# A change to a kernel

A Trainium2 kernel in Tile. Each change is traced through the code before it is run; then its result is given, and at the end why.

## The inputs

From the reference program:

~~~python
D_MODEL = 1024
BATCH = 1
SEQ = 256
DEPTH = 2
HEAD_DIM = 64
ATTN_WIDTH = D_MODEL
N_Q_HEADS = ATTN_WIDTH // HEAD_DIM
N_KV_HEADS = N_Q_HEADS // 4
Q_PER_KV = N_Q_HEADS // N_KV_HEADS
KV_WIDTH = N_KV_HEADS * HEAD_DIM
WINDOW = 128
ATTN_BLOCK = 128
D_INNER = D_MODEL
SSM_HEAD_DIM = 64
N_SSM_HEADS = D_INNER // SSM_HEAD_DIM
N_SSM_GROUPS = 2
SSM_HEADS_PER_GROUP = N_SSM_HEADS // N_SSM_GROUPS
D_STATE = 128
CONV_WIDTH = 4
CHUNK = 128
CONV_CH = D_INNER + 2 * N_SSM_GROUPS * D_STATE
MIX_WIDTH = ATTN_WIDTH + D_INNER
IN_SPLITS = tuple(int(s) for s in np.cumsum([ATTN_WIDTH, KV_WIDTH, KV_WIDTH, ATTN_WIDTH, D_INNER, CONV_CH]))
IN_WIDTH = IN_SPLITS[-1] + N_SSM_HEADS
DEEPNORM_ALPHA = (2.0 * DEPTH) ** 0.25
DEEPNORM_BETA = (8.0 * DEPTH) ** -0.25
LN_EPS = 1e-5
RMS_EPS = 1e-5
DEPTH_2 = 1
GRID_W = 64
EPS = 1e-6
D_CONV = 1024
CONV_WIDTH_2 = 3
N_HEADS = 8
N_KV_HEADS_2 = 2
HEAD_DIM_2 = 128
AXIS_DIM = HEAD_DIM_2 // 2
ROPE_THETA = 10000.0
Q_BLOCK = 128
def setup_inputs(seed=0):
    out = dict(first_inputs(seed))
    for name, value in second_inputs(seed + 1).items():
        if name != "x":
            out[name + "_2"] = value
    for name, value in third_inputs(seed + 2).items():
        if name != "x":
            out[name + "_3"] = value
    return out
def setup_inputs(seed=0):
    import zlib
    import numpy as np
    out = dict(_drawn_inputs(seed))
    spreads = {}
    factors = {'conv_b': 3.544,
     'ssm_norm_w': 3.882,
     'sinks': 4.005,
     'q_norm_g_2': 8.0,
     'k_norm_g_2': 8.0,
     'b_ada_3': 7.264,
     'norm_w_3': 7.271,
     'q_lora_norm_w_3': 8.0,
     'kv_lora_norm_w_3': 8.0,
     'w_uq_3': 3.139,
     'qn_nope_a_3': 8.0,
     'qn_rope_a_3': 8.0,
     'kn_nope_a_3': 8.0,
     'kn_rope_a_3': 8.0,
     'qn_b_3': 8.0,
     'kn_b_3': 8.0}
    for name, (base, spread) in spreads.items():
        noise = np.random.default_rng([zlib.crc32(name.encode()), seed]).standard_normal(out[name].shape)
        drawn = base * np.exp(spread * noise) if base else spread * noise
        out[name] = __import__('jax').numpy.asarray(drawn.astype(out[name].dtype))
    for name, factor in factors.items():
        out[name] = (out[name] * factor).astype(out[name].dtype)
    return out
~~~

## The kernel

This version passes the check below. Parts that the changes do not touch are left out, as marked.

~~~python
import math
from contextlib import ExitStack
from itertools import chain, cycle, islice, zip_longest
import numpy as np
import concourse.bass as bass
import concourse.tile as tile
from concourse import mybir
F32 = mybir.dt.float32
F32R = mybir.dt.float32r
I32 = mybir.dt.int32
AF = mybir.ActivationFunctionType
ALU = mybir.AluOpType
AX = mybir.AxisListType.X
PSUM = bass.MemoryType.PSUM
P = 128
T = 256
D = 1024
NT = T // P
NK = D // P
ALPHA = 4.0 ** 0.25
NEG = 1.0e30
GR = 2048
def _perm_attn():
    cols = []
    for gp in range(2):
        for i in range(4):
            for p in range(2):
                h = 4 * (2 * gp + p) + i
                cols += range(64 * h, 64 * h + 64)
    return np.array(cols)
PERM_ATTN = _perm_attn()
PERM_ROPE = np.concatenate([np.arange(0, 128, 2), np.arange(1, 128, 2)])
class Packer:
    def __init__(self):
        self.parts, self.off, self.kt, self.at = [], {}, {}, 0
# ... lines 36 to 49 left out
    def array(self):
        return np.concatenate(self.parts)
class Cols:
    def __init__(self):
        self.parts, self.off, self.n = [], {}, 0
    def add(self, name, v):
        v = np.asarray(v)
        a = v.reshape(-1, P).T
        self.off[name] = (self.n, a.shape[1])
        self.parts.append(a)
        self.n += a.shape[1]
    def array(self):
        return np.ascontiguousarray(np.concatenate(self.parts, axis=1))
class Rows:
    def __init__(self):
        self.parts, self.off, self.n = [], {}, 0
    def add(self, name, v):
        v = np.asarray(v).reshape(-1)
        self.off[name] = (self.n, v.size)
        self.parts.append(v)
        self.n += v.size
    def array(self):
        return np.ascontiguousarray(np.concatenate(self.parts or [np.zeros(1, np.float32)]))[None, :]
def consts():
    f = np.float32
    i = np.arange(P)
    c = Cols()
    c.parts.append(np.eye(P, dtype=f)); c.off["ident"] = (c.n, P); c.n += P
# ... lines 78 to 85 left out
    c.parts.append(np.tile(np.arange(32, dtype=f), (P, 1))); c.off["iota"] = (c.n, 32); c.n += 32
# ... lines 87 to 90 left out
def pack_block1(L, a):
    f = lambda n: np.asarray(a[n])
    w_in, w_out = f("w_in"), f("w_out")
    for l in range(2):
        w = w_in[l]
        q, k, v, za, zs, xbc, dt = np.split(w, np.cumsum([1024, 256, 256, 1024, 1024, 1536]), axis=1)
        L.pk.add(f"q{l}", q[:, PERM_ATTN], 8, 256)
        L.pk.add(f"k{l}", k, 8, 256)
        L.pk.add(f"v{l}", np.concatenate([v, dt], axis=1), 3, 272)
        L.pk.add(f"bc{l}", xbc[:, 1024:], 8, 256)
        L.pk.add(f"xs{l}", xbc[:, :1024], 8, 256)
# ... lines 102 to 117 left out
def pack_block2(L, a):
    f = lambda n: np.asarray(a[n + "_2"])[0]
    w = f("w_in")
    cb, cc, cx, q, k, v, gc, ga = np.split(w, np.cumsum([1024, 1024, 1024, 1024, 256, 256, 1024]), axis=1)
    hp = lambda m: m.reshape(m.shape[0], -1, P)[:, :, PERM_ROPE].reshape(m.shape[0], -1)
    L.pk.add("mq", hp(q), 8, 256)
    L.pk.add("mkv", np.concatenate([hp(k), v], axis=1), 4, 512)
    for i in range(4):
        s = slice(256 * i, 256 * i + 256)
        L.pk.add(f"mcc{i}", cc[:, s], 8, 256)
        L.pk.add(f"mcx{i}", cx[:, s], 8, 256)
        L.pk.add(f"mcb{i}", cb[:, s], 8, 256)
    L.pk.add("mgc", gc, 8, 256)
    L.pk.add("mga", ga, 8, 256)
    L.pk.add("mco", f("w_conv_out"), 8, 256)
    L.pk.add("mao", f("w_attn_out"), 8, 256)
    L.pk.add("mo", f("w_o"), 2, 1024)
    L.cols.add("n1g", f("norm1_g"))
    L.cols.add("n2g", f("norm2_g"))
# ... lines 137 to 148 left out
    tab = np.concatenate([rot, np.tile(np.cos(ang), (2, 1)), np.tile(np.sin(ang), (2, 1))], axis=1)
# ... lines 150 to 153 left out
    w2 = f("w2").reshape(16, 2, 2, 4, P, D).transpose(0, 3, 1, 4, 2, 5)
    wm = np.empty((16, 24, P, GR), np.float32)
    wm[:, 0:16:2] = w1.reshape(16, 8, P, GR)
    wm[:, 1:16:2] = w3.reshape(16, 8, P, GR)
    wm[:, 16:] = w2.reshape(16, 8, P, GR)
    L.big["wm"] = wm
def pack_block3(L, a):
    f = lambda n: np.asarray(a[n + "_3"])
    w = f("w_in")[0]
    cq, ckv, kr, ga, qb, kb, vb, fb, gb, ma, mb = np.split(
        w, np.cumsum([384, 256, 32, 512, 512, 512, 512, 8, 512, 1024]), axis=1)
    L.pk.add("ada", f("w_ada")[0], 4, 512)
    L.pk.add("kvf", np.concatenate([kr, fb, kb, vb], axis=1), 4, 356)
    L.pk.add("lora", np.concatenate([cq, ckv], axis=1), 8, 256)
    L.pk.add("ga3", ga, 8, 256)
    L.pk.add("qb", qb, 8, 256)
    L.pk.add("gb3", gb, 8, 256)
    L.pk.add("ma3", ma, 8, 256)
    L.pk.add("mb3", mb, 8, 256)
    L.pk.add("uq", f("w_uq")[0], 3, 512)
    L.pk.add("ukv", f("w_ukv")[0], 2, 512)
    L.pk.add("bra", f("w_branch_a")[0], 4, 512)
    L.pk.add("brb", f("w_branch_b")[0], 4, 512)
    L.pk.add("out3", f("w_out")[0], 2, 1024)
    one = np.ones(64, np.float32)
    L.cols.add("nw3", f("norm_w")[0])
    L.cols.add("qlw", f("q_lora_norm_w")[0])
    L.cols.add("kvlw", f("kv_lora_norm_w")[0])
    L.cols.add("qnb", np.tile(f("qn_b")[0], 2))
    L.cols.add("knb", np.tile(f("kn_b")[0], 2))
# ... lines 184 to 186 left out
    L.rows.add("bf", f("b_f")[0])
    L.rows.add("qnr", f("qn_rope_a")[0])
    L.rows.add("knr", f("kn_rope_a")[0])
    L.big["bada"] = np.ascontiguousarray(f("b_ada")[0].reshape(6, 512))
    L.big["posn"] = np.ascontiguousarray(f("positions")[0].reshape(NT, P).T)
    i = np.arange(P)
    j = np.arange(2 * P)
    z = np.float32(0)
    q = np.concatenate([np.where(i[None, :] // 64 <= i[:, None] // 64, z, np.float32(-NEG)),
                        np.where(j[None, :] // 64 <= (i[:, None] + P) // 64, z, np.float32(-NEG)),
                        np.where(i[None, :] <= i[:, None], z, np.float32(NEG)),
                        np.where(j[None, :] <= i[:, None] + P, z, np.float32(NEG))], axis=1)
    L.big["mask3"] = np.ascontiguousarray(q.astype(np.float32))
    sel = np.zeros((P, P), np.float32)
    sel[[0, 1, 32, 64, 96]] = 1.0
    half = np.zeros((P, 2), np.float32)
    half[:64, 0] = 1.0
    half[64:, 1] = 1.0
    inv = np.float32(10000.0) ** (-np.arange(0, 32, 2, dtype=np.float32) / np.float32(32))
    L.big["ada_c"] = np.ascontiguousarray(np.concatenate([sel, half, np.tile(inv, (P, 1))], axis=1).astype(np.float32))
class Net:
    def __init__(self, tc, L, ap, ctx, tags, raw_bufs=4, half_bufs=3, ahead=2):
        self.tc, self.nc, self.L, self.ap = tc, tc.nc, L, ap
        self.const = ctx.enter_context(tc.tile_pool(name="const", bufs=1))
        self.act = ctx.enter_context(tc.tile_pool(name="act", bufs=1))
        self.ps = ctx.enter_context(tc.tile_pool(name="ps", bufs=1, space=PSUM))
        self.tags, self.raw_bufs, self.half_bufs, self.ahead = tags, raw_bufs, half_bufs, ahead
        self.stream = "n"
        self.back = iter(())
        self.extra = {}
        self.lagn = 2
        self.moe_stream([], ["raw"])
        nc = self.nc
        n = L.cst.n
        self.cst = self.const.tile([P, n], F32, name="cst")
        self.colt = self.const.tile([P, L.cols.n], F32, name="colt")
        nr = max(1, L.rows.n)
        self.rowt = self.const.tile([P, nr], F32, name="rowt")
        self.ident = self.c("ident")
        self.ones = self.c("ones")
    def consts(self):
        nc, ap = self.nc, self.ap
        nc.sync.dma_start(self.cst, ap["cst"])
        nc.sync.dma_start(self.colt, ap["cols"])
        nc.sync.dma_start(self.rowt, ap["rows"].to_broadcast([P, self.rowt.shape[1]]))
    def cut(self, t, shape):
        n = int(np.prod(shape[1:]))
        t = t[:, :n]
        if len(shape) == 3:
            t = t.rearrange("p (a b) -> p a b", a=shape[1])
        elif len(shape) == 4:
            t = t.rearrange("p (a b c) -> p a b c", a=shape[1], b=shape[2])
        return t
    def sm(self, shape, name, dt=F32):
        n = int(np.prod(shape[1:]))
        for size, bufs in ((16, 12), (64, 10 if self.stream == "s" else 4), (160, 1)):
            if n <= size:
                return self.cut(self.act.tile([P, size], dt, name=name, tag=f"{self.stream}{size}", bufs=bufs), shape)
        raise ValueError(shape)
    def tl(self, tag, shape, name, dt=F32):
        size, bufs = self.tags[tag]
        return self.cut(self.act.tile([P, size], dt, name=name, tag=tag, bufs=bufs), shape)
    def a8(self, name, tag, dt=F32):
        return self.slot(tag, name, dt)
    def c(self, name):
        o, n = self.L.cst.off[name]
        return self.cst[:, o:o + n]
    def col(self, name):
        o, n = self.L.cols.off[name]
        return self.colt[:, o:o + n]
    def row(self, name):
        o, n = self.L.rows.off[name]
        return self.rowt[:, o:o + n]
    def mm(self, name="mm"):
        return self.ps.tile([P, 512], F32, name=name, tag="mm", bufs=3)
    def aux(self, name="aux"):
        return self.ps.tile([P, 512], F32, name=name, tag="aux", bufs=3)
    def po(self, name="o"):
        return self.ps.tile([P, 512], F32, name=name, tag="o", bufs=2)
    def slot(self, tag, name, dt=F32):
        bufs = {"raw": self.raw_bufs, "half": self.half_bufs}.get(tag, 1)
        return self.act.tile([P, GR], dt, name=name, tag=tag, bufs=bufs)
    def raw(self, off, n):
        t = self.slot("raw", "raw")
        src = bass.AP(tensor=self.ap["wd"].tensor, offset=self.ap["wd"].offset + off, ap=[[n, P], [1, n]])
        self.nc.sync.dma_start(t[:, :n], src)
        return t
    def plan(self, names):
        self.todo = self.halves(names)
        self.order = []
    def halves(self, names):
        nc = self.nc
        for name in names:
            extra = list(self.extra.get(name, ()))
            left = self.count(name)
            for off, k0, nk, c0, ncol in self.L.pk.off[name]:
                t = self.raw(off, nk * ncol)
                step = GR // 2 // ncol
                for s0 in range(0, nk, step):
                    s1 = min(nk, s0 + step)
                    n = (s1 - s0) * ncol
                    w = self.slot(extra.pop() if left <= len(extra) else "half", "whl", F32R)
                    left -= 1
                    hi, lo = w[:, :n], w[:, GR // 2:GR // 2 + n]
                    src = t[:, s0 * ncol:s1 * ncol]
                    nc.scalar.activation(hi, src, AF.Copy)
                    nc.vector.tensor_tensor(lo, src, hi.bitcast(F32), op=ALU.subtract)
                    v = lambda x: x.rearrange("p (k c) -> p k c", k=s1 - s0)
                    yield name, (k0 + s0, s1 - s0, c0, ncol, v(hi), v(lo))
    def prepare(self, n):
        for _ in range(n):
            nxt = next(self.todo, None)
            if nxt is not None:
                self.order.append(nxt)
    def count(self, name):
        return sum(-(-nk // (GR // 2 // ncol)) for _, _, nk, _, ncol in self.L.pk.off[name])
    def weights(self, name):
        for _ in range(self.count(name)):
            self.prepare(self.ahead + 1 - len(self.order))
            got, item = self.order.pop(0)
            assert got == name, (got, name)
            yield item
            next(self.back, None)
    def dense_f(self, name, x, evict, side=iter(()), every=1):
        nc = self.nc
# ... lines 312 to 314 left out
        for i, (k0, nk, c0, ncol, wh, wl) in enumerate(self.weights(name)):
# ... lines 316 to 332 left out
            if (i + 1) % every == 0:
                next(side, None)
    def dense_t(self, name, x, nkt, evict, head=0, tail=0, done=None, side=iter(())):
        ps = {}
        parts = []
        total = self.count(name)
        for i, part in enumerate(self.weights(name)):
            parts.append(part)
            next(side, None)
            if i + 1 < head or total - tail < i + 1 < total:
                continue
            if len(parts) == 1:
                self.rows_part(parts, range(NT), x, nkt, evict, ps)
            else:
                for t in range(NT):
                    self.rows_part(parts, (t,), x, nkt, evict, ps)
                    if done and i + 1 == total:
                        done(t)
            parts = []
    def rows_part(self, parts, tiles, x, nkt, evict, ps):
        nc = self.nc
        for k0, nk, c0, ncol, wh, wl in parts:
            step = min(512, ncol)
            for kk in range(nk):
                kt = k0 + kk
                xh, xl = x(kt)
                for t in tiles:
                    ts = slice(t * P, t * P + P)
                    for j in range(0, ncol, step):
# ... lines 362 to 366 left out
                        js = slice(j, j + n)
                        first, last = kt == 0, kt == nkt - 1
                        nc.tensor.matmul(o, xh[:, ts], wh[:, kk, js], start=first, stop=False, skip_group_check=True)
                        nc.tensor.matmul(o, xh[:, ts], wl[:, kk, js], start=False, stop=False, skip_group_check=True)
                        nc.tensor.matmul(o, xl[:, ts], wh[:, kk, js], start=False, stop=last, skip_group_check=True)
                        if last:
                            evict(o, t, c, n)
    def both(self, *gens):
        for _ in zip_longest(*gens):
            yield
    def lag(self, n):
        work, now = [], [0]
        def push(f):
            work.append((now[0] + n, f))
        def steps():
            while True:
                now[0] += 1
                while work and work[0][0] <= now[0]:
                    work.pop(0)[1]()
                yield
        def flush():
            while work:
                work.pop(0)[1]()
        return push, steps(), flush
    def drain(self, gen):
        for _ in gen:
            pass
    def kt(self, t):
        return t.rearrange("p (k t) -> p k t", t=T)
    def rstd(self, v, shape, name):
        V = self.nc.vector
        y = self.sm(shape, name + "y")
        t = self.sm(shape, name + "t")
        V.tensor_scalar(t.bitcast(I32), v.bitcast(I32), 1, None, op0=ALU.logical_shift_right)
        V.tensor_scalar(y.bitcast(I32), t.bitcast(I32), -1.0, float(0x5F3759DF), op0=ALU.mult, op1=ALU.add)
        for _ in range(3):
            V.tensor_tensor(t, y, y, op=ALU.mult)
            V.scalar_tensor_tensor(t, t, -0.5, v, op0=ALU.mult, op1=ALU.mult)
            V.scalar_tensor_tensor(y, t, 1.5, y, op0=ALU.add, op1=ALU.mult)
        return y
# ... lines 407 to 419 left out
    def cols_of(self, rows, evict):
        for k in range(0, NK, 4):
            pv = self.aux().rearrange("p (j q) -> p j q", j=4)
            for j in range(4):
                self.nc.tensor.transpose(pv[:, j], rows[:, (k + j) * P:(k + j + 1) * P], self.ident)
            evict(pv, k)
    def x_tile(self, rows, t, x, gain, bias=None):
        nc, V = self.nc, self.nc.vector
        xh, xl = x
        ts = slice(t * P, t * P + P)
        def ev(pv, k):
            y = None if bias is None else self.tl("ev", [P, 4, P], "xy")
            for j in range(4):
                f = k + j
                g = gain[:, f:f + 1]
                if bias is None:
                    nc.scalar.activation(xh[:, f, ts], pv[:, j], AF.Copy, scale=g)
                    V.scalar_tensor_tensor(xl[:, f, ts], pv[:, j], g, xh[:, f, ts].bitcast(F32), op0=ALU.mult,
                                           op1=ALU.subtract)
                else:
                    V.tensor_scalar(y[:, j], pv[:, j], g, bias[:, f:f + 1], op0=ALU.mult, op1=ALU.add)
            if bias is not None:
                self.split(xh[:, k:k + 4, ts], xl[:, k:k + 4, ts], y)
        self.cols_of(rows, ev)
    def new_x(self):
        return self.kt(self.a8("xh", "X", F32R)), self.kt(self.a8("xl", "Y", F32R))
    def rms_tile(self, rows, u):
        nc, V = self.nc, self.nc.vector
        ss = self.sm([P, 1], "rmss")
        nc.scalar.activation(u, rows, AF.Square, accum_out=ss)
        V.tensor_scalar(ss, ss, 1.0 / D, 1e-6, op0=ALU.mult, op1=ALU.add)
        V.tensor_scalar(u, rows, self.rstd(ss, [P, 1], "rms"), None, op0=ALU.mult)
    def split(self, hi, lo, src, eng=None):
        self.nc.scalar.activation(hi, src, AF.Copy)
        (eng or self.nc.vector).tensor_tensor(lo, src, hi.bitcast(F32), op=ALU.subtract)
    def silu2(self, dst, src, z):
        self.nc.scalar.activation(src, z, AF.Tanh, scale=0.5)
        self.nc.vector.scalar_tensor_tensor(dst, src, 1.0, z, op0=ALU.add, op1=ALU.mult)
    def layer1(self, l, h, x, pre, nxt):
        nc = self.nc
        V = nc.vector
        col, row = self.col, self.row
        S2 = [P, 2, T]
        xk = lambda kt: (x[0][:, kt], x[1][:, kt])
        vt = self.tl("vt", S2, "vt")
        dtr = self.sm([P, NT, 16], "dtr")
        def ev_v(ps, t, c0, n):
            nc.scalar.activation(vt[:, t], ps[:, 0:256], AF.Copy)
            V.tensor_tensor(dtr[:, t], ps[:, 256:272], row(f"dtb{l}"), op=ALU.add)
# ... lines 469 to 511 left out
        def ev_o(ps, t, c0, n):
            V.scalar_tensor_tensor(h[:, t, c0:c0 + n], h[:, t, c0:c0 + n], ALPHA, ps, op0=ALU.mult, op1=ALU.add)
        xo = lambda kt: (sh[:, kt], sl[:, kt]) if kt < 8 else (ah[:, kt - 8], al[:, kt - 8])
        def done(t):
            self.stream = "n"
            st = self.sm([P, 2, 6], "bnst")
            mv = self.sm([P, 2], "bnmv")
            ve = self.sm([P, 1], "bnve")
            for j in range(2):
                V.bn_stats(st[:, j], h[:, t, j * 512:(j + 1) * 512])
            V.bn_aggr(mv, st)
            V.tensor_scalar(ve, mv[:, 1:2], 1e-5, None, op0=ALU.add)
            rs = self.rstd(ve, [P, 1], "ln")
            V.tensor_scalar(h[:, t], h[:, t], mv[:, 0:1], rs, op0=ALU.subtract, op1=ALU.mult)
            nxt(t)
        pre()
        self.dense_t(f"wo{l}", xo, 16, ev_o, tail=self.half_bufs + len(self.extra.get(f"wo{l}", ())), done=done)
    def attention1(self, l, qT, kT, vt, oT):
# ... lines 530 to 535 left out
        KS = ((0, slice(0, 128)), (1, slice(128, 384)))
# ... lines 537 to 632 left out
    def ssd_decays(self, acs, bcT, M4, Cs):
        nc, V = self.nc, self.nc.vector
        U = self.c("U")
# ... lines 636 to 643 left out
        for hq in range(4):
            M = M4[hq // 2][:, hq % 2]
# ... lines 646 to 661 left out
    def ssd(self, l, steps, M4, Cs, xsT, bcT):
# ... lines 663 to 689 left out
        for hq in range(4):
            M = M4[hq // 2][:, hq % 2]
# ... lines 692 to 735 left out
    def block1(self, h):
# ... lines 737 to 745 left out
        for l in range(2):
# ... lines 747 to 751 left out
            def pre():
                for i in range(2):
                    gb.append(self.tl("b4", [P, D], "gb"))
                    nc.gpsimd.dma_start(gb[i], self.ap["lngb"][l:l + 1, i * D:(i + 1) * D].to_broadcast([P, D]))
                new.append(self.new_x())
            def nxt(t):
                if l == 0:
                    self.x_tile(h[:, t], t, new[0], self.col("lng0"), self.col("lnb0"))
                E = nc.gpsimd if l == 0 else V
                E.tensor_tensor(h[:, t], h[:, t], gb[0], op=ALU.mult)
                E.tensor_tensor(h[:, t], h[:, t], gb[1], op=ALU.add)
                if l == 1:
                    u = self.tl("s4", [P, D], "un")
                    self.rms_tile(h[:, t], u)
                    self.x_tile(u, t, new[0], self.col("n1g"))
            self.layer1(l, h, x, pre, nxt)
            x = new[0]
        return x
    def mixer(self, h, x, done):
        nc, V = self.nc, self.nc.vector
        col = self.col
# ... lines 773 to 780 left out
        def rope(dst, src):
            ps = self.aux()
            nc.tensor.matmul(ps, rot, src, start=True, stop=True)
            r = self.tl("at", S2, "rp")
            V.tensor_tensor(r, ps.rearrange("p (m t) -> p m t", m=2), sinT[:, None, :].to_broadcast(S2), op=ALU.mult)
            V.tensor_tensor(dst, src, cosT[:, None, :].to_broadcast(S2), op=ALU.mult)
            V.tensor_tensor(dst, dst, r, op=ALU.add)
        def ev_kv(ps, t, c0, n):
            nc.scalar.activation(kr[:, t], ps[:, 0:256], AF.Copy)
            nc.scalar.activation(vt[:, t], ps[:, 256:512], AF.Copy)
# ... lines 791 to 816 left out
            def rest():
                for j in range(2):
                    for t in range(NT):
                        c = 8 * t + m + j
                        nc.tensor.matmul(pq[:, c:c + 1], sq[:, j, t * P:t * P + P], self.ones[:, 0:1], start=True,
                                         stop=True)
                rope(qT[:, m:m + 2], q1)
# ... lines 824 to 840 left out
            def ev_cc(ps, m):
                nc.scalar.activation(cc, ps, AF.Copy)
            def ev_cx(ps, m):
                V.memset(u[:, :, 0:1], 0.0)
                V.memset(u[:, :, T + 1:T + 2], 0.0)
                V.tensor_tensor(u[:, :, 1:T + 1], ps, cc, op=ALU.mult)
                for j in range(2):
                    f = m0 + j
                    w = [col(f"mcw{k}")[:, f:f + 1] for k in range(3)]
                    V.tensor_scalar(acc[:, j], u[:, j, 1:T + 1], w[1], None, op0=ALU.mult)
                    V.scalar_tensor_tensor(acc[:, j], u[:, j, 0:T], w[0], acc[:, j], op0=ALU.mult, op1=ALU.add)
                    V.scalar_tensor_tensor(acc[:, j], u[:, j, 2:T + 2], w[2], acc[:, j], op0=ALU.mult, op1=ALU.add)
            def ev_cb(ps, m):
                V.tensor_tensor(acc, ps, acc, op=ALU.mult)
                self.split(ch[:, m0:m0 + 2], cl[:, m0:m0 + 2], acc)
# ... lines 856 to 863 left out
        self.dense_f("mco", (ch, cl), lambda ps, m: V.scalar_tensor_tensor(gc[:, m:m + 2], gc[:, m:m + 2], 1.0, ps,
                                                                           op0=ALU.add, op1=ALU.mult))
        self.fetch(2)
        def ev_ao(ps, m):
            ms = slice(m, m + 2)
            V.scalar_tensor_tensor(ga[:, ms], ga[:, ms], 1.0, ps, op0=ALU.add, op1=ALU.mult)
            V.tensor_tensor(gc[:, ms], gc[:, ms], ga[:, ms], op=ALU.add)
            nc.scalar.activation(mh[:, ms], gc[:, ms], AF.Copy, scale=0.5)
            V.scalar_tensor_tensor(ml[:, ms], gc[:, ms], 0.5, mh[:, ms].bitcast(F32), op0=ALU.mult, op1=ALU.subtract)
        self.dense_f("mao", (ah, al), ev_ao)
        self.fetch(4)
        self.dense_t("mo", lambda kt: (mh[:, kt], ml[:, kt]), NK,
                     lambda ps, t, c0, n: V.tensor_tensor(h[:, t, c0:c0 + n], h[:, t, c0:c0 + n], ps, op=ALU.add),
                     tail=self.half_bufs, done=done)
    def attention2(self, qT, kT, vt, sc, ah, al):
        nc, V = self.nc, self.nc.vector
# ... lines 880 to 915 left out
    def first_max(self, x, mx, shape, name):
        V = self.nc.vector
        n = shape[2]
        iota = self.c("iota")[:, None, :n].to_broadcast(shape)
        c = self.sm(shape, name + "c")
        i = self.sm(shape[:2], name + "i")
        V.tensor_tensor(c, x, mx[:, :, None].to_broadcast(shape), op=ALU.is_lt)
        V.scalar_tensor_tensor(c, c, 64.0, iota, op0=ALU.mult, op1=ALU.add)
        V.tensor_reduce(i, c, axis=AX, op=ALU.min)
        V.tensor_tensor(c, iota, i[:, :, None].to_broadcast(shape), op=ALU.is_equal)
        return c
    def route_start(self):
        wr = self.tl("bcT", [P, NK, 72], "wr")
        self.nc.gpsimd.dma_start(wr, self.ap["wr"])
        return wr, self.tl("at", [P, NT, 72], "lg")
    def route_tile(self, u, t, wr, lg):
        nc = self.nc
        pl = self.aux("pl")
        def ev(pv, k):
            y = self.tl("ev", [P, 4, P], "uT")
            for j in range(4):
                f = k + j
                nc.scalar.activation(y[:, j], pv[:, j], AF.Copy, scale=self.col("n2g")[:, f:f + 1])
                nc.tensor.matmul(pl[:, :72], y[:, j], wr[:, f], start=f == 0, stop=f == NK - 1)
        self.cols_of(u, ev)
        nc.vector.tensor_copy(lg[:, t], pl[:, :72])
    def route(self, lg):
        nc, V = self.nc, self.nc.vector
        self.stream = "s"
        s8 = [P, NT, 8]
        b8 = lambda x: x[:, :, None].to_broadcast(s8)
        gl = lg[:, :, 0:8]
        gm = self.sm([P, NT], "gm")
        V.tensor_reduce(gm, gl, axis=AX, op=ALU.max)
# ... lines 950 to 958 left out
        for t in range(NT):
            V.tensor_tensor(e4[:, t], lg[:, t, 8:72].rearrange("p (g e) -> p g e", g=8),
                            og[:, t, :, None].to_broadcast([P, 8, 8]), op=ALU.mult)
            V.tensor_reduce(sel[:, t], e4[:, t].rearrange("p g e -> p e g"), axis=AX, op=ALU.add)
# ... lines 963 to 983 left out
        A = self.tl("at", [P, NT, 64], "A")
        Wt = self.const.tile([P, NT, 64], F32, name="Wt")
# ... lines 986 to 996 left out
        pos = self.const.tile([P, NT, 64], F32, name="pos")
# ... lines 998 to 1002 left out
    def moe_group(self, u, pos4, w4, load, h, ytag="s4", done=None):
        nc, V = self.nc, self.nc.vector
        S = self.tl("ev", [P, NT, 4, 32], "S")
        W = self.tl("ev", [P, NT, 4, 32], "W")
# ... lines 1007 to 1029 left out
        for k in range(NK):
            for w, ps in ((0, p1), (1, p3)):
                raw = [x.rearrange("p (e f) -> p e f", e=2) for x in load(2 * k + w)]
                for e in range(4):
                    es = slice(32 * e, 32 * e + 32)
                    nc.tensor.matmul(ps[es], xg[:, k, es], raw[e // 2][:, e % 2], start=k == 0, stop=k == NK - 1, tile_position=(0, 32 * e))
        hs = self.tl("at", [P, 512], "hs")
        nc.scalar.activation(hs, p1, AF.Silu)
# ... lines 1038 to 1043 left out
        py = [self.po("py0"), self.po("py1")]
        for f in range(4):
            for q in range(2):
                raw = load(16 + 2 * f + q)
                for j in range(2):
                    e = 2 * q + j
                    es = slice(32 * e, 32 * e + 32)
                    for n in range(2):
                        nc.tensor.matmul(py[n][es], hT[:, f, es], raw[j][:, n * 512:(n + 1) * 512], start=f == 0,
                                         stop=f == 3, tile_position=(0, 32 * e))
        y = self.tl(ytag, [P, D], "y")
        for n in range(2):
            nc.scalar.activation(y[:, n * 512:(n + 1) * 512], py[n], AF.Copy)
        for t in range(NT):
            for n in range(2):
                ps = self.aux()
                ns = slice(n * 512, (n + 1) * 512)
                nc.tensor.matmul(ps, wt[:, t * P:(t + 1) * P], y[:, ns], start=True, stop=True)
                V.tensor_tensor(h[:, t, ns], h[:, t, ns], ps, op=ALU.add)
            if done:
                done(t)
    def moe_stream(self, early, ring):
        self.wm_slots = chain(early, cycle(ring))
        self.wm = []
    def fetch(self, n):
        for _ in range(n):
            g, j = divmod(len(self.wm), 24)
            t = self.slot(next(self.wm_slots), "wm")
            self.nc.sync.dma_start(t, self.ap["wm"][g, j])
            self.wm.append((t[:, :GR // 2], t[:, GR // 2:]))
    def moe_block(self, h, u, lg, done):
        pos, Wt, cnt = self.route(lg)
        self.moe_rest(u, pos, Wt, cnt, h)
        def load(g):
            def f(j):
                self.fetch(24 * g + j + 1 - len(self.wm))
                return self.wm[24 * g + j]
            return f
        for g in range(16):
            es = slice(4 * g, 4 * g + 4)
            self.stream = "n"
            self.moe_group(u, pos[:, :, es], Wt[:, :, es], load(g), h, done=done if g == 15 else None)
    def moe_rest(self, u, pos, Wt, cnt, h):
        nc, V, tc = self.nc, self.nc.vector, self.tc
        th = self.sm([P, 8], "th")
        V.tensor_scalar(th, self.c("iota")[:, 0:8], 32.0, 32.0, op0=ALU.mult, op1=ALU.add)
        V.tensor_scalar(th, th, cnt, None, op0=ALU.is_lt)
        n = self.sm([P, 1], "nr")
        V.tensor_reduce(n, th, axis=AX, op=ALU.add)
        ni = self.const.tile([P, 1], I32, name="ni")
        V.tensor_copy(ni, n)
        rounds = nc.values_load(ni[0:1, 0:1], min_val=0, max_val=7)
        pos2 = self.const.tile([P, NT, 64], F32, name="pos2")
        V.tensor_scalar(pos2, pos, -32.0, None, op0=ALU.add)
        with tc.For_i(0, rounds, 1):
            with tc.For_i(0, 16, 1) as g:
                def load(j):
                    src = self.ap["wm"][bass.ds(g, 1), j].rearrange("o p n -> (o p) n")
                    t = [self.tl("s4", [P, GR // 2], "wm") for _ in range(2)]
                    for i in range(2):
                        nc.sync.dma_start(t[i], src[:, i * (GR // 2):(i + 1) * (GR // 2)])
                    return t
                es = bass.ds(g * 4, 4)
                p4 = self.sm([P, NT, 4], "p4")
                w4 = self.sm([P, NT, 4], "w4")
                V.tensor_copy(p4, pos2[:, :, es])
                V.tensor_copy(w4, Wt[:, :, es])
                self.moe_group(u, p4, w4, load, h, "b4")
            V.tensor_scalar(pos2, pos2, -32.0, None, op0=ALU.add)
    def ada(self):
        nc, V = self.nc, self.nc.vector
        ac = self.const.tile([P, P + 2 + 16], F32, name="ada_c")
        nc.gpsimd.dma_start(ac, self.ap["ada_c"])
        sel, self.half, self.inv3 = ac[:, 0:P], ac[:, P:P + 2], ac[:, P + 2:P + 18]
        cT = self.col("c3")
        adac = self.const.tile([P, 16], F32, name="adac")
        self.gate3 = self.const.tile([P, D], F32, name="gate3")
        self.shift3 = adac[:, 0:8]
        self.wsc3 = self.const.tile([P, 8], F32, name="wsc3")
        for n in range(6):
            ps = self.mm()
            for k0 in range(2):
                off, _, nk, _, ncol = self.L.pk.off["ada"][2 * n + k0]
                raw = self.raw(off, GR).rearrange("p (k c) -> p k c", k=4)
                yield
                for j in range(4):
                    nc.tensor.matmul(ps[32 * j:32 * j + 32], cT[:, 4 * k0 + j:4 * k0 + j + 1].to_broadcast([P, 32]), raw[:, j],
                                     start=k0 == 0, stop=k0 == 1, tile_position=(0, 32 * j))
                yield
# ... lines 1133 to 1145 left out
    def tables3(self):
# ... lines 1147 to 1162 left out
        self.cs3 = self.const.tile([P, NT, 32], F32, name="cos3")
        self.sn3 = self.const.tile([P, NT, 32], F32, name="sin3")
# ... lines 1165 to 1180 left out
    def head_rstd(self, x, sq, n, name):
        nc, V = self.nc, self.nc.vector
        a, b = x.shape[1], x.shape[2]
        nc.scalar.activation(sq, x, AF.Square)
        ss = self.sm([P, a, b], name + "ss")
        V.tensor_reduce(ss, sq, axis=AX, op=ALU.add)
        V.tensor_scalar(ss, ss, 1.0 / n, 1e-6, op0=ALU.mult, op1=ALU.add)
        return self.rstd(ss, [P, a, b], name)
    def rotate3(self, dst, x, tmp, heads):
        V = self.nc.vector
        sh, s2 = [P, NT, heads, 32], [P, NT, heads, 16]
        cs, sn = self.cs3[:, :, None, :], self.sn3[:, :, None, :]
        V.tensor_tensor(tmp[:, :, :, 0:16], x[:, :, :, 16:32], sn[:, :, :, 0:16].to_broadcast(s2), op=ALU.mult)
        V.tensor_tensor(tmp[:, :, :, 16:32], x[:, :, :, 0:16], sn[:, :, :, 16:32].to_broadcast(s2), op=ALU.mult)
        V.tensor_tensor(x, x, cs.to_broadcast(sh), op=ALU.mult)
        if list(dst.shape) == sh:
            V.tensor_tensor(dst, x, tmp, op=ALU.add)
        else:
            V.tensor_tensor(x, x, tmp, op=ALU.add)
            V.tensor_copy(dst, x.to_broadcast(list(dst.shape)))
    def attend3(self, kind, qT, kT, v, gate2, yh, yl, mask, qsc=None, cum=None):
        nc, V = self.nc, self.nc.vector
        S = {}
        KS = ((0, slice(0, P)), (1, slice(P, 3 * P)))
# ... lines 1205 to 1265 left out
    def block3(self, h, x, out):
        nc, V = self.nc, self.nc.vector
        col, row = self.col, self.row
        S2 = [P, 2, T]
        xk = lambda kt: (x[0][:, kt], x[1][:, kt])
        masks = {}
        for i, (kind, tag) in enumerate((("a", "kT"), ("b", "vt"))):
# ... lines 1273 to 1277 left out
        def ev_kvf(ps, t, c0, n):
            for dst, a, b in ((krf, 0, 40), (kb, 40, 552), (vb, 552, 1064)):
                lo, hi = max(a, c0), min(b, c0 + n)
                if lo < hi:
                    nc.scalar.activation(dst[:, t, lo - a:hi - a], ps[:, lo - c0:hi - c0], AF.Copy)
        self.dense_t("kvf", xk, NK, ev_kvf, head=4)
        q8, kv8 = self.a8("qkb", "A4"), self.a8("g3", "A5")
        qbT, kbT = (q8[:, 1024 * i:1024 * i + 1024].rearrange("p (m t) -> p m t", m=4) for i in range(2))
# ... lines 1286 to 1288 left out
        def ev_qb(ps, m):
            sq = self.tl("ev", S2, "sqq")
            nc.scalar.activation(sq, ps, AF.Square)
            nc.scalar.activation(qbT[:, m:m + 2], ps, AF.Copy, scale=col("qnb"))
            def rest():
                for j in range(2):
                    for t in range(NT):
                        c = 8 * t + 2 * (m + j)
                        nc.tensor.matmul(pq[:, c:c + 2], sq[:, j, t * P:t * P + P], self.half, start=True, stop=True)
            push(rest)
        self.dense_f("qb", x, ev_qb, steps)
        lh, ll, lq = self.kt(self.a8("lh", "A0", F32R)), self.kt(self.a8("ll", "A1", F32R)), self.kt(self.a8("lq", "A2"))
        def ev_lora(ps, m):
            for j in range(ps.shape[1]):
                f = m + j
                g = col("qlw")[:, f:f + 1] if f < 3 else col("kvlw")[:, f - 3:f - 2]
                nc.scalar.activation(lq[:, f], ps[:, j], AF.Square)
                nc.scalar.activation(lh[:, f], ps[:, j], AF.Copy, scale=g)
                V.scalar_tensor_tensor(ll[:, f], ps[:, j], g, lh[:, f].bitcast(F32), op0=ALU.mult, op1=ALU.subtract)
        fox = self.fox_start(krf, kb, kbT, pq)
        self.dense_f("lora", x, ev_lora, self.both(islice(steps, 2), fox))
        flush()
        self.stream = "n"
# ... lines 1312 to 1322 left out
        self.drain(fox)
        for n, g in (("gb3", gb), ("ga3", ga)):
            self.dense_f(n, x, lambda ps, m, g=g: self.silu2(g[:, m:m + 2], self.tl("ev", S2, "zth"), ps))
        qsc, cum = self.fox
        y8 = self.a8("yb", "A6", F32R)
# ... lines 1328 to 1332 left out
        def ev_uq(ps, t, c0, n):
            nc.scalar.activation(qa[:, t].rearrange("p h d -> p (h d)")[:, c0:c0 + n], ps, AF.Copy, scale=lr[:, t:t + 1])
        def ev_ukv(ps, t, c0, n):
            pv = ps.rearrange("p (h d) -> p h d", d=P)
            h0 = c0 // P
            nc.scalar.activation(ka[:, t, h0:h0 + 4, 0:64], pv[:, :, 0:64], AF.Copy, scale=lr[:, 2 + t:3 + t])
            nc.scalar.activation(va[:, t, 64 * h0:64 * h0 + 256].rearrange("p (h d) -> p h d", d=64), pv[:, :, 64:P],
                                 AF.Copy, scale=lr[:, 2 + t:3 + t])
        self.dense_t("uq", lambda kt: (lh[:, kt], ll[:, kt]), 3, ev_uq, side=side)
        self.dense_t("ukv", lambda kt: (lh[:, 3 + kt], ll[:, 3 + kt]), 2, ev_ukv, side=side)
        qaT, kaT = self.kt(self.a8("qaT", "A0")), self.kt(self.a8("kaT", "A1"))
        ya = [None, None]
        side = chain(side, self.mla_start(qa, ka, krf, qaT, kaT))
        mb = self.kt(self.a8("mb", "A3"))
        self.dense_f("mb3", x, lambda ps, m: nc.scalar.activation(mb[:, m:m + 2], ps, AF.Tanh, scale=0.5), side)
        self.drain(side)
        ma = self.kt(self.a8("ma", "A2"))
        y8 = self.a8("ya", "A4", F32R)
        ya = [y8[:, 1024 * i:1024 * i + 1024].rearrange("p (m t) -> p m t", m=4) for i in range(2)]
        side = self.attend3("a", qaT, kaT, va, ga, *ya, masks["a"])
        self.dense_f("ma3", x, lambda ps, m: nc.scalar.activation(ma[:, m:m + 2], ps, AF.Tanh, scale=0.5), side)
        self.dense_f("brb", yb, lambda ps, m: V.scalar_tensor_tensor(mb[:, m:m + 2], mb[:, m:m + 2], 1.0, ps, op0=ALU.add,
                                                                     op1=ALU.mult), side)
        self.drain(side)
        mh, ml = self.kt(self.a8("mh", "X", F32R)), self.kt(self.a8("ml", "Y", F32R))
        def ev_a(ps, m):
            ms = slice(m, m + 2)
            V.scalar_tensor_tensor(ma[:, ms], ma[:, ms], 1.0, ps, op0=ALU.add, op1=ALU.mult)
            V.tensor_tensor(ma[:, ms], ma[:, ms], mb[:, ms], op=ALU.add)
            nc.scalar.activation(mh[:, ms], ma[:, ms], AF.Copy, scale=0.5)
            V.scalar_tensor_tensor(ml[:, ms], ma[:, ms], 0.5, mh[:, ms].bitcast(F32), op0=ALU.mult, op1=ALU.subtract)
        self.dense_f("bra", ya, ev_a)
        def ev_o(ps, t, c0, n):
            y = self.tl("ev", [P, 512], "yo")
            V.tensor_tensor(y, ps, self.gate3[:, c0:c0 + n], op=ALU.mult)
            V.tensor_tensor(h[:, t, c0:c0 + n], h[:, t, c0:c0 + n], y, op=ALU.add)
            nc.sync.dma_start(out[:, t, c0:c0 + n], h[:, t, c0:c0 + n])
        self.dense_t("out3", lambda kt: (mh[:, kt], ml[:, kt]), NK, ev_o)
    def fox_start(self, krf, kb, kbT, pq):
        nc, V = self.nc, self.nc.vector
# ... lines 1373 to 1389 left out
        U = self.c("U")
# ... lines 1391 to 1433 left out
        yield
        for xa, dst, g in ((qa, qaT, "q96"), (ka, kaT, "k96")):
            for hd in range(0, 8, 2):
                pv = self.aux().rearrange("p (m t) -> p m t", m=2)
                for j in range(2):
                    for t in range(NT):
                        nc.tensor.transpose(pv[:96, j, t * P:t * P + P], xa[:, t, hd + j], self.ident)
                nc.scalar.activation(dst[:96, hd:hd + 2], pv[:96], AF.Copy, scale=col(g)[:96])
                if hd % 4:
                    yield
def make_layout(a, blocks=(1, 2, 3)):
    L = Layout()
    L.pk, L.cols, L.rows, L.cst, L.big = Packer(), Cols(), Rows(), consts(), {}
    if 1 in blocks:
        x = np.asarray(a["x"])[0]
        L.big["xT"] = np.ascontiguousarray(x.T.reshape(NK, P, T).transpose(1, 0, 2))
        L.big["x"] = np.ascontiguousarray(x.reshape(NT, P, D).transpose(1, 0, 2))
        pack_block1(L, a)
    if 2 in blocks:
        pack_block2(L, a)
    if 3 in blocks:
        pack_block3(L, a)
    arrays = {"wd": L.pk.array(), "cols": L.cols.array(), "rows": L.rows.array(), "cst": L.cst.array(), **L.big}
    return L, arrays
TAGS = dict(kT=(512, 1), vt=(512, 1), bcT=(1024, 1), ev=(520, 6), at=(512, 6), b4=(1024, 2), s4=(1536, 2))
EXTRA = dict(wo0=("A1", "A2", "A5"), wo1=("A1", "A2", "A5"), mkv=("A0",), kvf=("A1",))
DENSE = ([f"{n}{l}" for l in range(2) for n in ("v", "bc", "xs", "k", "q", "zs", "za", "wo")]
         + ["mkv", "mq"] + [f"{n}{i}" for i in range(4) for n in ("mcc", "mcx", "mcb")] + ["mgc", "mga", "mco", "mao", "mo"]
         + ["kvf", "qb", "lora", "gb3", "ga3", "uq", "ukv", "mb3", "ma3", "brb", "bra", "out3"])
EARLY = ["A5", "A6", "A4", "A3", "A1", "A0", "half", "half", "half", "A2", "X", "raw", "raw", "raw", "raw"]
def build(tc, L, ap, out):
    with ExitStack() as ctx:
        net = Net(tc, L, ap, ctx, TAGS)
        net.extra = EXTRA
        h = net.const.tile([P, NT, D], F32, name="hres")
        net.plan(DENSE)
        x = net.block1(h)
        net.back = net.ada()
        u8 = []
        def to_route(t):
            if t == 0:
                u = net.a8("un", "Y")
                u8.extend([u[:, :D], u[:, D:]])
                u8.extend(net.route_start())
            net.rms_tile(h[:, t], u8[t])
            net.route_tile(u8[t], t, *u8[2:])
        net.moe_stream(EARLY, EARLY)
        net.mixer(h, x, to_route)
        net.drain(net.back)
        net.fetch(len(EARLY) - 6 - 4)
        net.tables3()
        x3 = []
        def to_x3(t):
            if t == 0:
                x3.extend(net.new_x())
            u = net.tl("s4", [P, D], "un")
            net.rms_tile(h[:, t], u)
            net.x_tile(u, t, x3, net.wsc3, net.shift3)
        net.moe_block(h, u8[:2], u8[3], to_x3)
        net.block3(h, x3, out)
def kernel(**inputs):
    import concourse.bacc as bacc
    from concourse.bass_utils import run_bass_kernel_spmd
    L, arrays = make_layout(inputs)
    nc = bacc.Bacc("TRN2", target_bir_lowering=False, num_devices=1)
    ap, feed = {}, {}
    for n, v in arrays.items():
        feed[f"in_{n}_dram"] = v
        ap[n] = nc.dram_tensor(f"in_{n}_dram", v.shape, mybir.dt.from_np(v.dtype), kind="ExternalInput").ap()
    out = nc.dram_tensor("out_0_dram", (P, NT, D), F32, kind="ExternalOutput").ap()
    with tile.TileContext(nc) as tc:
        build(tc, L, ap, out)
    r = run_bass_kernel_spmd(nc, [feed], core_ids=[0])
    y = np.asarray(r.results[0]["out_0_dram"])
    return np.ascontiguousarray(y.transpose(1, 0, 2)).reshape(1, T, D)
~~~

## The check

Each version is built for the chip and then run in the instruction-level simulator with its race detector on. The run must end, and the outputs must be finite and agree with the reference within bounds. A version can fail by a data race, a semaphore race, a deadlock, NaN or inf, wrong values, a read of memory that it has not written, or a refusal by the build. The simulator fills memory that was never written with NaN and refuses most reads of bytes that still belong to an earlier tile. Tile gives a tile its slot at its first write; tiles of one tag take their slots in the order in which the code first writes them, while other ready work may be reordered; a deadlock over slots is found when the kernel is built. The race detector takes semaphore waits and drains, with what follows from them, as order. Queue order serves between TensorE's matmuls and transposes, except in the row-tile case below; on another engine it does not order a compute instruction's write after an earlier compute instruction's read, whatever the distance. It also counts as data races, when nothing orders them, two engines on one PSUM bank and 32-partition quadrant, reads included; two matmuls from different row tiles of one tiling mode into one bank and quadrant; and two Pool instructions in which different Q7 cores both read or both write the same 16 partitions, the cores being counted from each operand's start partition. A wait on an engine's compute instruction covers its earlier compute instructions. Most reads of SBUF or PSUM bytes last written under another tensor's name are refused, padding included.

## Change 1, to the kernel above

~~~diff
--- before.py
+++ after.py
@@ -211,6 +211,7 @@
         self.act = ctx.enter_context(tc.tile_pool(name="act", bufs=1))
         self.ps = ctx.enter_context(tc.tile_pool(name="ps", bufs=1, space=PSUM))
         self.tags, self.raw_bufs, self.half_bufs, self.ahead = tags, raw_bufs, half_bufs, ahead
+        self.rings = {n: cycle([f"{n}{i}" for i in range(m)]) for n, m in (("raw", raw_bufs), ("half", half_bufs))}
         self.stream = "n"
         self.back = iter(())
         self.extra = {}
@@ -264,8 +265,9 @@
     def po(self, name="o"):
         return self.ps.tile([P, 512], F32, name=name, tag="o", bufs=2)
     def slot(self, tag, name, dt=F32):
-        bufs = {"raw": self.raw_bufs, "half": self.half_bufs}.get(tag, 1)
-        return self.act.tile([P, GR], dt, name=name, tag=tag, bufs=bufs)
+        if tag in self.rings:
+            tag = next(self.rings[tag])
+        return self.act.tile([P, GR], dt, name=name, tag=tag, bufs=1)
     def raw(self, off, n):
         t = self.slot("raw", "raw")
         src = bass.AP(tensor=self.ap["wd"].tensor, offset=self.ap["wd"].offset + off, ap=[[n, P], [1, n]])
@@ -1071,12 +1073,14 @@
             t = self.slot(next(self.wm_slots), "wm")
             self.nc.sync.dma_start(t, self.ap["wm"][g, j])
             self.wm.append((t[:, :GR // 2], t[:, GR // 2:]))
-    def moe_block(self, h, u, lg, done):
+    def moe_block(self, h, u, lg, done, last=lambda: None):
         pos, Wt, cnt = self.route(lg)
         self.moe_rest(u, pos, Wt, cnt, h)
         def load(g):
             def f(j):
                 self.fetch(24 * g + j + 1 - len(self.wm))
+                if 24 * g + j == 383:
+                    last()
                 return self.wm[24 * g + j]
             return f
         for g in range(16):
@@ -1458,8 +1462,8 @@
 TAGS = dict(kT=(512, 1), vt=(512, 1), bcT=(1024, 1), ev=(520, 6), at=(512, 6), b4=(1024, 2), s4=(1536, 2))
 EXTRA = dict(wo0=("A1", "A2", "A5"), wo1=("A1", "A2", "A5"), mkv=("A0",), kvf=("A1",))
 DENSE = ([f"{n}{l}" for l in range(2) for n in ("v", "bc", "xs", "k", "q", "zs", "za", "wo")]
-         + ["mkv", "mq"] + [f"{n}{i}" for i in range(4) for n in ("mcc", "mcx", "mcb")] + ["mgc", "mga", "mco", "mao", "mo"]
-         + ["kvf", "qb", "lora", "gb3", "ga3", "uq", "ukv", "mb3", "ma3", "brb", "bra", "out3"])
+         + ["mkv", "mq"] + [f"{n}{i}" for i in range(4) for n in ("mcc", "mcx", "mcb")] + ["mgc", "mga", "mco", "mao", "mo"])
+DENSE3 = (["kvf", "qb", "lora", "gb3", "ga3", "uq", "ukv", "mb3", "ma3", "brb", "bra", "out3"])
 EARLY = ["A5", "A6", "A4", "A3", "A1", "A0", "half", "half", "half", "A2", "X", "raw", "raw", "raw", "raw"]
 def build(tc, L, ap, out):
     with ExitStack() as ctx:
@@ -1489,7 +1493,7 @@
             u = net.tl("s4", [P, D], "un")
             net.rms_tile(h[:, t], u)
             net.x_tile(u, t, x3, net.wsc3, net.shift3)
-        net.moe_block(h, u8[:2], u8[3], to_x3)
+        net.moe_block(h, u8[:2], u8[3], to_x3, lambda: net.plan(DENSE3) or net.prepare(3))
         net.block3(h, x3, out)
 def kernel(**inputs):
     import concourse.bacc as bacc
~~~

### Trace

**1. Hunks in order.**
- `Net.__init__`: adds `self.rings`, two cycles of names: `raw0..raw3`, `half0..half2`.
- `slot`: a "raw" or "half" request takes the next name in its cycle. Every tile made here is [128, 2048] with `bufs=1`. Pools "raw" x4 and "half" x3 become seven one-slot tags.
- `moe_block`: new argument `last`, called inside `f(j)` when `24*g+j == 383`, after `fetch` and before the return.
- `DENSE` is cut after "mo"; `DENSE3` holds the block 3 names.
- `build`: passes a lambda that runs `plan(DENSE3)` and then `prepare(3)`.

**2. Construction.** `self.rings` is set before `self.moe_stream([], ["raw"])`, and that call makes no tile. `raw_bufs=4` and `half_bufs=3` are assigned just above. No attribute in the printed code is named `rings`; `ada` sets `self.half`, which is another name. The tag strings meet none of X, Y, A0..A6, ev, at, b4, s4, n16, s64.

**3. Space.** Before: 4 + 3 slots of 2048*4 = 8192 bytes per partition. After: seven tags of 8192 bytes each. Growth is nil.

**4. Does fixed rotation stall where any free slot served?** It would if one ring tile stayed alive while the ring came round to it and its reader needed the newcomer. Halves: `weights` keeps `ahead+1 = 3` items and pops in order, so tiles are consumed first in, first out. First trips take half0, half1, half2; item 3 takes half0, coded after item 0 is popped. In a middle trip item n takes half(n mod 3) when `EXTRA` has not intervened; an `EXTRA` pop does not advance the ring, and FIFO remains.

**5. The tails.** `wo` has tail 3+3 = 6: three ring halves, then extras popped as A5, A2, A1. The next name's prepared halves are coded before the held parts are read, and need the oldest held part's slot. The held matmuls read only weights already written and `xo`, never the next name's halves. All three half slots were occupied there before too, and the oldest part is the first released. No cycle arises.

**6. Raws.** `halves` retains one raw until its second half is made. `ada` takes a raw, yields once, then runs its matmuls. Between that load and its readers at most one `prepare` trip occurs, making at most one raw at these steps. Ring distance is 4, so nothing is lapped. Lines of `block1`, `mixer` and `ada` are left out, so another `slot` caller there cannot be examined.

**7. End of `mo`.** It has 8 k-tiles of width 1024, `step = 1024//1024 = 1`, hence 8 halves. After the eighth, `next(self.todo, None)` gives None and `prepare` appends nothing. With `order` at 3, 2, 1 the last pops still succeed and match "mo". The tail holds three halves in three tags. `order` is then empty, so the reset in `plan` discards no item.

**8. Prefetch after the mixer.** Printed fetches are 2 and 4, then `15-6-4 = 5`: three halves, A2, X. The three half tiles take three distinct tags, each after the `mo` part that held it. Previously two kvf halves occupied that ring through the MoE phase; now none do. The loops in `moe_rest` use `tl("s4")`, `tl("b4")` and others, no ring tag, so they cannot disturb the rings.

**9. Where does the hook fire?** Group 15 calls `load(16+2f+q)`; f=3, q=1 gives j=23 and 360+23 = 383, exactly once. The inner `load(j)` of `moe_rest` is a different function. `plan` returns None, so `or` goes on to `prepare(3)`.

**10. Which slots does `prepare(3)` touch?** 381 mod 15 = 6, so stream tiles 381, 382, 383 are the three "half" entries, in tags h, h+1, h+2. The new halves take h, h+1, h+2 again. kvf has ncol 356, `step = 1024//356 = 2`, two halves per four-k raw, so two raws are drawn. Raws 371..374 were the last in the raw ring and are j=11..14, already read. Halves h and h+1 replace tiles whose matmuls precede in code.

**11. Third half: does it overwrite tile 383 before it is read?** Its first write, `nc.scalar.activation(hi, src, AF.Copy)`, is coded before the `nc.tensor.matmul(py[n][es], ...)` reads of 383. The slot is given at first write and only once the older tile is released, and release depends on all accessors, the later matmuls included. So the activation is ordered after them, and they read the streamed data.

**12. Does that ordering close a cycle?** Matmuls of 383 need its DMA (coded earlier, with its own predecessor in that tag already consumed), `hT` and `py`. None needs the third half. The activation is not ready and can be passed by other ACT work, such as the copy of `py` into `y`. The old code had the same shape at `mo`: a kvf half written in code before three held parts were read. The wait runs one way only.

**13. Block 3 start.** `weights("kvf")` finds three items, `prepare(0)`, name matches. With `head=4` the fourth part needs tag h, freed by part 1 after both row tiles use it. In code, t=0 part 4 precedes t=1 part 1. Is that a cycle? The t=1 matmuls on part 1 are ready work with another output row tile, so they may be scheduled first; three slots for four held parts was already the count before. The PSUM lines of `rows_part` are left out. The `kvf` extra A1 serves the last of 12; stream tile 379 in A1 was read at j=19.

**14. Data and remaining names.** Raw loads write `t[:, :n]` and the split reads inside it. Halves write both spans of n that matmuls read. `new_x` in `to_x3` comes from `done`, after the hook; `prepare` reads neither X nor Y. `back` is exhausted by then. Arithmetic and operand dtypes are unchanged.

**15. Weighing.** No printed line gives a fault. The riskiest access is the third kvf half taking tile 383's slot, closed by the release depending on every accessor and by those matmuls not needing the new tile. Residual risk lies in left-out `slot` users and the `head=4` schedule. The forecast is a pass.

Verdict before the run: it passes the check (chance of passing: 84 in 100).

### Result

The version passed the check.

## Why change 1 passed

A near version deadlocked:

~~~text
DeadlockException: Deadlock detected!
Tile wm_7343 (needed by I-7344, InstDMACopy from kernel.py::1074) is waiting for a slot of tag 'half0' of pool 'act' (bufs=1); all of that tag's slots are held by whl_7197.
Tile wm_7345 (needed by I-7346, InstDMACopy from kernel.py::1074) is waiting for a slot of tag 'half1' of pool 'act' (bufs=1); all of that tag's slots are held by whl_7200.
Tile wm_7998 (needed by I-7999, InstDMACopy from kernel.py::1074) is waiting for a slot of tag 'A2' of pool 'act' (bufs=1); all of that tag's slots are held by wm_7347.
[cut]
~~~

From that version to this one:

~~~diff
--- before.py
+++ after.py
@@ -1074,5 +1074,5 @@
             self.nc.sync.dma_start(t, self.ap["wm"][g, j])
             self.wm.append((t[:, :GR // 2], t[:, GR // 2:]))
-    def moe_block(self, h, u, lg, done):
+    def moe_block(self, h, u, lg, done, last=lambda: None):
         pos, Wt, cnt = self.route(lg)
         self.moe_rest(u, pos, Wt, cnt, h)
@@ -1080,4 +1080,6 @@
             def f(j):
                 self.fetch(24 * g + j + 1 - len(self.wm))
+                if 24 * g + j == 383:
+                    last()
                 return self.wm[24 * g + j]
             return f
@@ -1461,6 +1463,6 @@
 EXTRA = dict(wo0=("A1", "A2", "A5"), wo1=("A1", "A2", "A5"), mkv=("A0",), kvf=("A1",))
 DENSE = ([f"{n}{l}" for l in range(2) for n in ("v", "bc", "xs", "k", "q", "zs", "za", "wo")]
-         + ["mkv", "mq"] + [f"{n}{i}" for i in range(4) for n in ("mcc", "mcx", "mcb")] + ["mgc", "mga", "mco", "mao", "mo"]
-         + ["kvf", "qb", "lora", "gb3", "ga3", "uq", "ukv", "mb3", "ma3", "brb", "bra", "out3"])
+         + ["mkv", "mq"] + [f"{n}{i}" for i in range(4) for n in ("mcc", "mcx", "mcb")] + ["mgc", "mga", "mco", "mao", "mo"])
+DENSE3 = (["kvf", "qb", "lora", "gb3", "ga3", "uq", "ukv", "mb3", "ma3", "brb", "bra", "out3"])
 EARLY = ["A5", "A6", "A4", "A3", "A1", "A0", "half", "half", "half", "A2", "X", "raw", "raw", "raw", "raw"]
 def build(tc, L, ap, out):
@@ -1492,5 +1494,5 @@
             net.rms_tile(h[:, t], u)
             net.x_tile(u, t, x3, net.wsc3, net.shift3)
-        net.moe_block(h, u8[:2], u8[3], to_x3)
+        net.moe_block(h, u8[:2], u8[3], to_x3, lambda: net.plan(DENSE3) or net.prepare(3))
         net.block3(h, x3, out)
 def kernel(**inputs):
~~~

The weak place is the change from one "half" tag with three interchangeable slots to three one-slot tags. `weights` prepares `ahead + 1`, three items, then pops one, so a `DENSE` running past "mo" leaves two kvf halves unread. Their readers in `block3` need `x3`, which exists only after the MoE.

The near version is that case. whl_7197 and whl_7200 hold 'half0' and 'half1', and wm_7343 and wm_7345 ask for those exact tags from `self.slot(next(self.wm_slots), "wm")`. The MoE waits for the stream tiles, the tiles for the kvf halves' release, and the halves for block 3. wm_7347, in A2, lies later in the stream, so wm_7998 queues behind it. In the kernel before the change, any free slot of "half" served, so the third slot carried all stream halves.

Here `DENSE` ends at "mo", so `next(self.todo, None)` adds nothing and all three tags are free after the mixer. `if 24 * g + j == 383: last()` draws three kvf halves only once every stream tile has been fetched; no later `fetch` needs their tags. The third half waits for tile 383's matmuls, which do not need it.

The message gives the first half of the rule: a tile waits for a slot of its own tag. The second half is how Tile releases tiles: the slot is held until all accessors of the tile in it have finished.

On a chip. No chip run of this version is shown, and a pass in the simulator leaves that open.

The trace in hindsight. The forecast was right. Step 8 decided it: "Previously two kvf halves occupied that ring through the MoE phase; now none do." It did not spell out the cycle that those two would cause with fixed tags. Steps 9 to 12 close the new hook.

Step 5 is false in "need the oldest held part's slot": `ahead + 1` is three, so two halves of the next name are coded before the held parts are read, and they need the two oldest parts' slots. No cycle follows.

Step 13's "may be scheduled first" was a guess about the scheduler, with `rows_part` partly left out; the pass settles that no deadlock arises there. Step 6 left unseen `slot` callers open; the pass settles these for this check.

To carry over. When a shared tag with several slots is split into fixed one-slot tags, look for prefetched tiles whose readers come after a long phase that cycles through the same tags. Count what the prefetch leaves unread at the phase's start, and check that a resumed prefetch comes after the phase's last slot request.
